# A change to a kernel

A Trainium2 kernel in Tile. Each change is traced through the code before it is run; then its result is given, and at the end why.

## The inputs

From the reference program:

~~~python
D_MODEL = 1024
BATCH = 1
SEQ = 512
DEPTH = 2
HEAD_DIM = 64
SB_HEADS = 4
DIL_HEADS = 4
HGRN_HEADS = 4
HGRN_DK = 128
HGRN_DV = 128
SB_WIDTH = SB_HEADS * HEAD_DIM
DIL_WIDTH = DIL_HEADS * HEAD_DIM
HGRN_WIDTH = HGRN_HEADS * HGRN_DV
HGRN_KDIM = HGRN_HEADS * HGRN_DK
MIX_WIDTH = SB_WIDTH + DIL_WIDTH + HGRN_WIDTH
IN_SPLITS = (SB_WIDTH, SB_WIDTH, SB_WIDTH, DIL_WIDTH, DIL_WIDTH, DIL_WIDTH, HGRN_KDIM, HGRN_KDIM, HGRN_WIDTH, HGRN_WIDTH)
IN_WIDTH = 3 * SB_WIDTH + 3 * DIL_WIDTH + 2 * HGRN_KDIM + 2 * HGRN_WIDTH
D_FF = 2816
QBLK = 128
HGRN_CHUNK = 64
DIL_PATTERNS = ((128, 1), (512, 4), (2048, 16))
ROPE_THETA = 10000.0
EPS = 1e-6
LB_FLOOR = 1e-30
NEG_BIG = -1e30
N_MOD = 9
HALF_STEP = 0.5
kernel_name = "hymba_style_sb_dilated_hgrn2_macaron_block"
_drawn_inputs = setup_inputs
def setup_inputs(seed: int = 0) -> dict:
    key = jax.random.key(seed)
    ks = jax.random.split(key, 16)
    def nrm(k, shape, scale):
        return jax.random.normal(k, shape, jnp.float32) * scale
    return {
        "x": nrm(ks[0], (BATCH, SEQ, D_MODEL), 1.0),
        "c": nrm(ks[1], (BATCH, D_MODEL), 1.0),
        "w_mod": nrm(ks[2], (DEPTH, D_MODEL, N_MOD * D_MODEL), D_MODEL ** -0.5),
        "b_mod": nrm(ks[3], (DEPTH, N_MOD * D_MODEL), 0.02),
        "ffn1_w_gate": nrm(ks[4], (DEPTH, D_MODEL, D_FF), D_MODEL ** -0.5),
        "ffn1_w_up": nrm(ks[5], (DEPTH, D_MODEL, D_FF), D_MODEL ** -0.5),
        "ffn1_w_down": nrm(ks[6], (DEPTH, D_FF, D_MODEL), D_FF ** -0.5),
        "w_in": nrm(ks[7], (DEPTH, D_MODEL, IN_WIDTH), D_MODEL ** -0.5),
        "w_out": nrm(ks[8], (DEPTH, MIX_WIDTH, D_MODEL), MIX_WIDTH ** -0.5),
        "q_norm_g": 1.0 + nrm(ks[9], (DEPTH, HEAD_DIM), 0.02),
        "k_norm_g": 1.0 + nrm(ks[10], (DEPTH, HEAD_DIM), 0.02),
        "hgrn_norm_g": 1.0 + nrm(ks[11], (DEPTH, HGRN_DV), 0.02),
        "hgrn_lb_logits": nrm(ks[12], (DEPTH, HGRN_KDIM), 0.5),
        "ffn2_w_gate": nrm(ks[13], (DEPTH, D_MODEL, D_FF), D_MODEL ** -0.5),
        "ffn2_w_up": nrm(ks[14], (DEPTH, D_MODEL, D_FF), D_MODEL ** -0.5),
        "ffn2_w_down": nrm(ks[15], (DEPTH, D_FF, D_MODEL), D_FF ** -0.5),
    }
def setup_inputs(seed=0):
    import zlib
    import numpy as np
    out = dict(_drawn_inputs(seed))
    spreads = {}
    factors = {'q_norm_g': 8.0, 'k_norm_g': 8.0, 'hgrn_norm_g': 6.767, 'hgrn_lb_logits': 6.372}
    for name, (base, spread) in spreads.items():
        noise = np.random.default_rng([zlib.crc32(name.encode()), seed]).standard_normal(out[name].shape)
        drawn = base * np.exp(spread * noise) if base else spread * noise
        out[name] = __import__('jax').numpy.asarray(drawn.astype(out[name].dtype))
    for name, factor in factors.items():
        out[name] = (out[name] * factor).astype(out[name].dtype)
    return out
~~~

## The kernel

This version passes the check below. Parts that the changes do not touch are left out, as marked.

~~~python
import heapq
from collections import deque
from functools import partial
import numpy as np
import concourse.bass as bass
import concourse.tile as tile
from concourse import mybir
from concourse._compat import with_exitstack
F32 = mybir.dt.float32
F32R = mybir.dt.float32r
U8 = mybir.dt.uint8
AF = mybir.ActivationFunctionType
ALU = mybir.AluOpType
P = 128
S = 512
D = 1024
ND = D // P
FF = 2816
NF = FF // P
DEPTH = 2
NT = S // P
HALF = S // 2
EPS = 1e-6
LB_FLOOR = 1e-30
NEG = -1e30
LN_SPLIT = 2.0 ** -40
# ... lines 27 to 37 stand in the diff
LANES = 4
CUTS = (range(5), range(5, 6))
TAKE = ((0, 2, 2, 1, 1, 1, 1, 1, 1, 1, 1), (0, 2, 1, 1, 1, 1, 1, 1, 1, 1, 1), (0, 1, 1, 1, 1, 1, 1, 1, 1, 1, 1), (0,) * 11)
# ... lines 41 to 43 left out
BU, BF, BH = -0.3, 0.35, (-0.5, 0.1)
BR = -0.15
BA = (-0.1, -0.1)
# ... lines 47 to 52 stand in the diff
_KEEP = ("head_mean", "cos", "sin", "dil")
def _constants():
    i = np.arange(P)
# ... lines 56 to 80 left out
class Engine:
    def __init__(self, flow, real, name):
        self.flow, self.real, self.name = flow, real, name
    def __getattr__(self, op):
        fn = getattr(self.real, op)
        def call(*args, **kw):
            ins = fn(*args, **kw)
# ... lines 88 to 94 left out
class Pool:
    def __init__(self, flow, pool, tag, shape, n):
        self.flow, self.pool, self.tag, self.shape, self.n = flow, pool, tag, shape, n
        self.free_at = [0.0] * n
    def get(self, dt=F32):
        assert self.free_at, self.tag
        t = self.pool.tile(self.shape, dt, tag=self.tag, name=self.tag)
        self.flow.ready[t.tensor.name] = heapq.heappop(self.free_at)
        self.flow.owner[t.tensor.name] = self
        return t
    def put(self, *tiles):
        for t in tiles:
            heapq.heappush(self.free_at, self.flow.used.get(t.tensor.name, 0.0))
    def room(self, n, spare):
        return len(self.free_at) >= n + spare
class Slots:
    def __init__(self, flow, pool, n):
        self.flow, self.pool, self.free_at = flow, pool, [0.0] * n
        self.open = {F32: [], F32R: []}
        self.parents = {}
    def whole(self, dt=F32R, name="u"):
        t0 = heapq.heappop(self.free_at)
        t = self.pool.tile([P, 2 * S], dt, tag="u", name=name)
        n = t.tensor.name
        self.parents[n] = t
        self.flow.halved.add(n)
        for i in range(2):
            self.flow.ready[n, i] = t0
        return t
    def get(self, dt=F32):
        if self.open[dt]:
            self.open[dt].sort(key=lambda h: h[0])
            _, t, i = self.open[dt].pop(0)
            self.flow.ready[t.tensor.name, i] = max(self.flow.ready[t.tensor.name, i], self.flow.used.get((t.tensor.name, i), 0.0))
        else:
            t, i = self.whole(dt), 0
            self.open[dt].append((self.flow.ready[t.tensor.name, 1], t, 1))
        return t[:, i * S:(i + 1) * S]
# ... lines 133 to 135 left out
    def put(self, *tiles):
        for t in tiles:
            n, used = t.tensor.name, self.flow.used
            for k in self.flow.keys(t):
                i = k[1]
                spot = self.open[t.dtype]
                other = [h for h in spot if h[1].tensor.name == n]
                if other:
                    spot.remove(other[0])
                    heapq.heappush(self.free_at, max(used.get((n, 0), 0.0), used.get((n, 1), 0.0)))
                else:
                    spot.append((used.get(k, 0.0), self.parents[n], i))
    def room(self, n, spare):
        one = len(self.open[F32]) if n == 1 else 0
# ... lines 150 to 160 stand in the diff
    def room(self, n, spare):
        return self.n + n <= self.most and len(self.slots.free_at) >= n + spare
class Step:
    __slots__ = ("engine", "deps", "need", "spare", "bias")
    def __init__(self, engine, *deps, need=(), spare=0, bias=None):
        self.engine, self.deps, self.need, self.spare, self.bias = engine, deps, need, spare, bias
class Flow:
    HOP = 0.3
    MARGIN = 0.65
    def __init__(self):
# ... lines 171 to 176 stand in the diff
            if op == "transpose":
                return 0.109
            if ins[0].dtype == F32R:
                return max(0.112, 0.0133 + n / 2400.0)
            return 2 * max(0.112, n / 1200.0)
        psum = any(a.space == bass.MemoryType.PSUM for a in [out, *ins])
        column = any(a.free_size() == 1 for a in ins)
        if eng == "ACT":
            return 0.18 + n * 0.00085 + 0.05 * column
        if eng == "DVE":
            if op == "tensor_reduce":
                n = ins[0].free_size()
            fast = op in ("tensor_copy", "tensor_scalar") and not psum
            return (0.2 if fast else 0.15) + n * (0.00053 if fast else 0.00108)
        if eng == "POOL":
            return 0.1 + n * (0.0011 if op == "tensor_scalar" else 0.0022)
        return 0.0
    def keys(self, a):
# ... lines 195 to 199 left out
        return tuple((n, i) for i in range(o // S, e // S + 1))
    def account(self, eng, op, out, ins):
        if eng == "SP":
# ... lines 203 to 208 left out
            self.clk["SP"] = start + size / 350e3
            end = self.clk["SP"] + 2.0
        else:
            t = self.clk[eng]
            for a in [out, *ins]:
# ... lines 214 to 220 stand in the diff
            for n in self.keys(a):
                self.used[n] = max(self.used.get(n, 0.0), end)
        for n in self.keys(out):
            self.used[n] = max(self.used.get(n, 0.0), end)
            self.ready[n] = max(end, self.ready.get(n, 0.0)) if eng == "PE" else end
            self.writer[n] = eng
    def spawn(self, gen, rank):
        self.serial += 1
        s = [rank, self.serial, gen, None]
        self.advance(s)
# ... lines 231 to 252 left out
    def run(self):
        while self.streams:
            best = None
            for s in self.streams:
# ... lines 257 to 263 left out
                key = (t + (0.35 * s[0] if bias is None else bias), s[0], s[1])
# ... lines 265 to 270 left out
def trunk(ctx, tc, x, c, w_mod, b_mod, f1g, f1u, f1d, w_in, w_out, qng, kng, hng, lbl, f2g, f2u, f2d, cf, out):
    nc = tc.nc
    F = Flow()
    V, A, G, T, Q, Q2 = (Engine(F, e, n) for e, n in (
        (nc.vector, "DVE"), (nc.scalar, "ACT"), (nc.gpsimd, "POOL"), (nc.tensor, "PE"), (nc.sync, "SP"),
        (nc.gpsimd, "SP")))
    def space(name, bufs, **kw):
        return ctx.enter_context(tc.tile_pool(name=name, bufs=bufs, **kw))
    const = space("const", 1)
    col = space("col", 16)
# ... lines 281 to 288 stand in the diff
        return col.tile([P, 8], F32, tag="c", name="c")[:, :w]
    def fixed(shape, dt, name):
        return const.tile(shape, dt, name=name)
    ident = fixed([P, P], F32, "ident")
    quads = fixed([P, P], F32, "quads")
    kept = fixed([P, sum(_CW[k] for k in _KEEP)], F32, "kept")
# ... lines 295 to 304 left out
    qg = fixed([P, DEPTH], F32, "qg")
    acc = fixed([P, D], F32, "acc")
    LB = [fixed([P, DEPTH * NT], F32, f"lb{n}") for n in "abcd"]
    lb_big = fixed([P, DEPTH * NT], U8, "lb_big")
    C, off, src = {}, 0, {}
    for k in _CF:
        src[k] = slice(off, off + _CW[k])
# ... lines 312 to 316 left out
    done = set()
    def when(*keys):
        return lambda: all(k in done for k in keys)
    def mod(l, j, d):
# ... lines 321 to 323 left out
        ps = B.get()
# ... lines 325 to 337 left out
    def opening():
        hs = [U.pair() for _ in range(ND)]
# ... lines 340 to 361 left out
        raw = [load(0)]
# ... lines 363 to 368 left out
        ps = B.get()
# ... lines 370 to 388 left out
        A.activation(r4, r4, AF.Ln, scale=1.0 / D, bias=eps_c)
        A.activation(r4, r4, AF.Exp, scale=-0.5)
# ... lines 391 to 414 left out
        for _ in bias_columns(0, tb):
            pass
        U.put(tb)
        ps = B.get()
# ... lines 419 to 438 left out
        def products(which, ds):
            for d in ds:
                for i in range(2):
                    triple(outs[2 * which + i], *part(ws[which], d, i), *hs[d], d == 0, d == ND - 1)
        def split(r, engine):
            ws.append([])
# ... lines 445 to 456 stand in the diff
        split(raw[0], V)
        modulate(1)
        split(raw[1], G)
# ... lines 460 to 474 left out
        products(1, (2, 3))
        shift_scale(3, sums)
        products(0, (4, 5))
# ... lines 478 to 484 stand in the diff
        products(1, (6, 7))
        release(ws[1])
        return hs, outs, [[tmp[k][:, :HALF], tmp[k + 4][:, :HALF], tmp[k][:, HALF:], tmp[k + 4][:, HALF:]]
# ... lines 488 to 513 left out
    def lower_bounds():
# ... lines 515 to 518 left out
        b, nb, c0, dl = LB
# ... lines 520 to 549 left out
        A.activation(c0, lb, AF.Ln, scale=-1.0, bias=1.0)
# ... lines 551 to 575 left out
    def plan():
        mods = [(l, j, q) for l, j in MODS for q in range(4)]
        def take(n):
            for _ in range(min(n, len(mods))):
                yield ("mod", *mods.pop(0))
        def through(l, j):
            while (l, j) in {m[:2] for m in mods}:
# ... lines 583 to 595 stand in the diff
                if last:
                    continue
                for name in PROJ.split(","):
                    c0 = COLUMNS[name] if name in COLUMNS else COLUMNS[name[0]] + 256 * int(name[1])
                    yield ("w", [(0, w_in[l, :, c0:c0 + 256], ND, 256)])
# ... lines 601 to 606 left out
    items = list(plan())
    weights = deque()
    mod_queue = deque()
    hold = []
    def background():
        while True:
            if not mod_queue:
                if "fed" in done:
                    return
                yield lambda: bool(mod_queue) or "fed" in done
# ... lines 617 to 631 stand in the diff
                V.tensor_reduce(part, acc.rearrange("p (b w) -> p b w", w=32), mybir.AxisListType.X, ALU.add,
                                apply_transpose=True)
                yield Step("PE", part, need=((B, 1),), bias=0.0)
                ps = B.get()
                T.matmul(ps[:, :32], quads, part, start=True, stop=True)
                yield Step("DVE", ps, bias=0.0)
                pv = ps[:, :32].rearrange("p (d r) -> p d r", r=4)
                for r in range(4):
                    rows = slice(32 * r, 32 * r + 32)
                    cols = slice(j * ND, (j + 1) * ND)
                    V.scalar_tensor_tensor(MOD[l][rows, cols], pv[rows, :, r], 0.5 if j in (2, 8) else 1.0,
                                           bcol[l][rows, cols], ALU.mult, ALU.add)
# ... lines 644 to 661 stand in the diff
            return BH[min(len(hold) - 1, 1)]
        return BF if weights else BU
    def feed():
# ... lines 665 to 727 stand in the diff
            yield lambda: bool(weights)
        return weights.popleft()
    def release(w):
        for parts in w:
            WS.put(*parts)
    def part(w, k, i=None):
        o = slice(0, 256) if i is None else slice(i * P, (i + 1) * P)
        return tuple(z[:, k % 4, o] for z in w[k // 4])
    def triple(ps, wh, wl, xh, xl, start, stop, skip=False):
# ... lines 737 to 748 stand in the diff
                z = t[:, o:o + S].rearrange("p (v f) -> p v f", v=2)
            else:
                i, j = a
                hi = hs[4 * j + k][0]
# ... lines 753 to 761 stand in the diff
            for k in range(4):
                wh, wl = quarter(q, k)
                xh, xl = rows(a, k)
                yield Step("PE", xl, wh, wl)
                triple(ps, wh, wl, xh, xl, begin and k == 0, k == 3, True)
            done.add((uid, n))
# ... lines 768 to 772 left out
        lo, hi = slice(0, HALF), slice(HALF, S)
# ... lines 774 to 804 left out
    def combine(phase, sums, quads4, sh):
# ... lines 806 to 809 left out
        for k in range(4):
# ... lines 811 to 814 left out
            for names in (("x5", "x6"), ("x3", "x7")):
# ... lines 816 to 839 left out
                A.copy(zv[:, :, 0], cv)
                yield Step("DVE", c, z)
                V.tensor_sub(zv[:, :, 1], cv, zv[:, :, 0])
                if n == "x7":
                    U.put(c, keep)
            U.put(*{id_(v): v for v in quads4[k]}.values())
# ... lines 846 to 853 stand in the diff
        for i, d in enumerate(order):
            yield when((phase, d, t))
            yield Step("ACT", X[d], bias=BA[t])
            A.activation(sq if i else ss, X[d][:, cs], AF.Square)
# ... lines 858 to 862 left out
        ps = B.get()
# ... lines 864 to 867 left out
        A.activation(r, r, AF.Exp, scale=-0.5)
# ... lines 869 to 880 left out
        for d in range(ND + 1):
            if d < ND:
# ... lines 883 to 889 left out
                A.activation(hs[d][0][:, cs], tmp[d % len(tmp)], AF.Identity, bias=mod(l, jsh, d))
            if d:
                e = d - 1
                hi, lo = hs[e]
                yield Step("DVE", hi, bias=BN[t])
# ... lines 895 to 906 stand in the diff
        return hs
    sums = {}
    def drop_h(hs):
        for h in hs:
            U.put(*h)
    def drop(ps):
        F.owner[ps.tensor.name].put(ps)
    def residual(phase, d, ps, l, jg, cs):
        if jg != 5 or not isinstance(phase, tuple):
            yield when(("mod", l, jg))
        yield Step("DVE", ps, bias=BR)
        V.scalar_tensor_tensor(X[d][:, cs], ps[:, cs], mod(l, jg, d), X[d][:, cs], ALU.mult, ALU.add)
        drop(ps)
        for t in range(2):
            if cs.start <= t * HALF and cs.stop >= (t + 1) * HALF:
                done.add((phase, d, t))
    FULL = slice(0, S)
    HALVES = (slice(0, HALF), slice(HALF, S))
    def dense(ps, w, i, acts):
        for k in range(len(acts)):
            wh, wl = part(w, k, i)
            yield Step("PE", acts[k][1], wh, wl)
            triple(ps, wh, wl, acts[k][0], acts[k][1], k == 0, k == len(acts) - 1)
    def first(phase, hs, pools, fins):
        ws, banks = [], []
        for t in range(2):
            for j in range(2):
                if t == 0:
                    ws.append((yield from next_weight()))
                    yield Step("PE", need=((pools[j], 2),))
                    banks.append([pools[j].get() for _ in range(2)])
                w = ws[j]
                for k in range(ND):
                    yield when(("h", phase, k, t))
                    yield Step("PE", hs[k][1], *part(w, k))
                    for i, ps in enumerate(banks[j]):
                        triple(ps[:, HALVES[t]], *part(w, k, i),
                               hs[k][0][:, HALVES[t]], hs[k][1][:, HALVES[t]], k == 0, k == ND - 1)
                if t:
                    release(w)
                    for i in range(2):
                        F.spawn(fins[j](i, banks[j][i]), 0)
        hold.clear()
    def ffn(phase, l, jsh, hs, last):
# ... lines 951 to 958 stand in the diff
                yield Step("ACT", ps, need=((U, 1),), spare=6)
                s = U.get()
                A.activation(s, ps, AF.Silu)
                M.put(ps)
                gates[f] = s
                done.add((phase, "g", f))
# ... lines 965 to 1007 left out
            for f in range(f0, f0 + n, 2):
                if f == 0 and phase == 0:
                    hs, outs, quads4 = opening()
# ... lines 1011 to 1023 left out
                if f in fast:
                    yield when((phase, "sums"))
                    for name, pools, fin in (("g", (M, M, B), gate_seven), ("u", (B, B, B), up_seven)):
                        w = yield from next_weight()
                        yield Step("PE", need=tuple((p, pools.count(p)) for p in (M, B) if p in pools))
                        banks = [p.get() for p in pools]
# ... lines 1030 to 1035 left out
                for pool, fin in ((M, gate_out), (B, up_out)):
                    w = yield from next_weight()
                    for i in range(2):
                        yield Step("PE", need=((pool, 1),))
                        ps = pool.get()
                        yield from dense(ps, w, i, hs)
                        F.spawn(fin(f + i, ps), 0)
                    release(w)
            final = f0 + n == NF
# ... lines 1045 to 1054 stand in the diff
                yield Step("PE", need=((M, 1),))
                ps = M.get()
                for k in range(n):
                    yield when(keys[k])
                    hi, lo = hid[k]
                    wh, wl = part(w, k, d % 2)
# ... lines 1061 to 1071 stand in the diff
                for t, cs in enumerate(HALVES):
                    for d in range(whole, ND):
                        if t == 0 and d % 2 == 0:
                            ws.append((yield from next_weight()))
                        w = ws[(d - whole) // 2]
                        yield from down(w, d, cs)
# ... lines 1078 to 1082 left out
    def last_next(l, jsh):
        return (l, 3) if jsh == 0 else (l + 1, 0)
    def to_hi(out_, in_, engines=("ACT", "DVE", "POOL")):
# ... lines 1086 to 1096 left out
    def mixer(phase, l, hs):
        b_l, nb_l, c0_l, dl_l = (v[:, l * NT:(l + 1) * NT] for v in LB)
        got = {}
        ys = {}
        def key(*k):
            return (phase, *k)
# ... lines 1103 to 1110 left out
        def proj_tok(name, fin):
            w = yield from next_weight()
            for t in range(NT):
                yield Step("PE", need=((M, 1),))
                ps = M.get()
                for k in range(ND):
                    wh, wl = part(w, k)
# ... lines 1118 to 1129 left out
        def out_split(scale):
            def fin(name, i, ps):
                yield Step("ACT", ps, need=((U, 2),), spare=RESERVE)
                hi, lo = U.get(F32R), U.get(F32R)
                if scale == 1.0:
                    A.copy(hi, ps)
                    yield Step("DVE", ps, hi)
                    V.tensor_sub(lo, ps, hi)
                else:
                    A.activation(hi, ps, AF.Copy, scale=scale)
                    yield Step("DVE", ps, hi)
                    V.scalar_tensor_tensor(lo, ps, scale, hi, ALU.mult, ALU.subtract)
                drop(ps)
# ... lines 1143 to 1148 stand in the diff
                got[name, t // 2] = (U.get(F32R), U.get(F32R))
                done.add(key(name, "slot", t // 2))
            else:
                yield when(key(name, "slot", t // 2))
                yield Step("ACT", ps)
            hi, lo = (z[:, (t % 2) * 256:(t % 2) * 256 + 256] for z in got[name, t // 2])
# ... lines 1155 to 1179 left out
        def gate(name, h, z):
# ... lines 1181 to 1183 left out
            s, e, a, kt = U.get(), U.get(), U.get(), U.get()
# ... lines 1185 to 1213 left out
        def hgrn(h):
# ... lines 1215 to 1296 left out
            kt = kd
# ... lines 1298 to 1326 left out
            o, sq = qe, U.get()
# ... lines 1328 to 1357 left out
        def attend(name, vname, h, wh, wl):
            hp, r = h // 2, 64 * (h % 2)
# ... lines 1360 to 1379 left out
            if got["left", name] == NT:
                for i in range(2):
                    U.put(*got[vname, i])
        def drop_qk(name, hp):
            got["qk", name, hp] = got.get(("qk", name, hp), 0) + 1
            if got["qk", name, hp] == 2:
                U.put(*got["q" + name, hp], *got["k" + name, hp])
# ... lines 1387 to 1395 stand in the diff
                kc, qc = slice(c_ * P, (c_ + 1) * P), slice(c_ * P, S)
                T.matmul(z, kh[:, kc], qh[:, qc], start=(c_ != 3), stop=False, skip_group_check=(c_ == 3))
                T.matmul(z, kh[:, kc], ql[:, qc], start=False, stop=False, skip_group_check=(c_ == 3))
                T.matmul(z, kl[:, kc], qh[:, qc], start=False, stop=False, skip_group_check=(c_ == 3))
                T.matmul(z[:, :P], ident_r, strict_r, start=False, stop=True, skip_group_check=(c_ == 3))
            drop_qk("a", hp)
# ... lines 1402 to 1404 left out
            order = (1, 2, 0)
# ... lines 1406 to 1420 left out
            wh, wl = [None] * 3, [None] * 3
# ... lines 1422 to 1442 left out
        def rotate(gcol, name):
            def fin(_, i, ps):
                yield Step("ACT", ps, need=((U, 3),), spare=RESERVE)
                raw, sq, sw = U.get(), U.get(), U.get()
                to_hi(raw, ps, ("ACT", "DVE"))
                A.activation(sq, ps, AF.Square)
                M.put(ps)
                yield Step("PE", sq, need=((B, 1),))
                pm = B.get()
                T.matmul(pm, C["head_mean"], sq, start=True, stop=True)
                yield Step("ACT", pm)
                A.activation(sq, pm, AF.Ln, bias=eps_c)
                A.activation(sq, sq, AF.Exp, scale=-0.5)
                B.put(pm)
                yield Step("DVE", sq, raw)
                V.scalar_tensor_tensor(raw, raw, gcol, sq, ALU.mult, ALU.mult)
                yield Step("POOL", raw)
                for b in range(4):
                    o, n = slice(32 * b, 32 * b + 32), slice(32 * (b ^ 1), 32 * (b ^ 1) + 32)
                    if b % 2:
                        G.tensor_scalar(sw[o], raw[n], 1.0, 0.0, ALU.mult, ALU.add)
                    else:
                        A.copy(sw[o], raw[n])
                yield Step("DVE", raw)
                V.tensor_mul(sq, raw, C["cos"])
                yield Step("DVE", sw)
# ... lines 1469 to 1474 stand in the diff
                yield Step("DVE", hi)
                V.tensor_sub(lo, sq, hi)
                U.put(sq)
                got[name, i] = (hi, lo)
                done.add(key(name, i))
            return fin
# ... lines 1481 to 1489 stand in the diff
                n = (i + 1) * P
                qc = slice(i * P, n)
                yield Step("PE", need=((B, 1),))
                s = B.get()
                T.matmul(s[:, :n], qh[:, qc], kh[:, :n], start=True, stop=False)
                T.matmul(s[:, :n], qh[:, qc], kl[:, :n], start=False, stop=False)
# ... lines 1496 to 1507 left out
            wh, wl = [None] * 3, [None] * 3
            for b, cs in ((1, (1, 3)), (2, (2,)), (0, (0,))):
# ... lines 1510 to 1512 left out
                for c_ in cs:
                    o = SEG[c_][1]
                    for i in range(c_, NT):
                        T.transpose(pt[:, o + (i - c_) * P:o + (i - c_ + 1) * P], part[i][:, c_ * P:(c_ + 1) * P], ident)
                yield Step("ACT", pt, need=((U, 2),))
                wh[b], wl[b] = U.get(F32R), U.get(F32R)
                A.copy(wh[b][:, :n], pt[:, :n])
                yield Step("DVE", wh[b])
                V.tensor_sub(wl[b][:, :n], pt[:, :n], wh[b][:, :n])
# ... lines 1522 to 1528 stand in the diff
            while True:
                if not tasks:
                    if over:
                        return
                    yield lambda: bool(tasks) or bool(over)
                    continue
                yield from tasks.popleft()
        for _ in range(LANES):
            F.spawn(lane(), 0)
# ... lines 1538 to 1544 stand in the diff
            kind, p = name[0], int(name[1]) if name[1].isdigit() else 0
            if kind == "i":
                yield from proj_tok(name, out_ih)
            elif kind == "v":
# ... lines 1549 to 1559 left out
        keys = [(key("ya", 0), key("ya", 1)), (key("ya", 2), key("ya", 3))] + [(key("yc", h),) for h in range(4)]
        def out_ac(w, d, ps, cs, stop, ks=range(6)):
            for k in ks:
                yield when(*keys[k])
                hi, lo = ys[names[k]]
                wh, wl = part(w, k, d % 2)
                yield Step("PE", lo, wh, wl)
                triple(ps[:, cs], wh, wl, hi[:, cs], lo[:, cs], k == 0, stop and k == 5)
        def out_b(w, d, ps, cs, start):
            for k in range(2):
                yield when(key("yb", 2 * k), key("yb", 2 * k + 1))
                hi, lo = ys["b", k]
                wh, wl = part(w, 4 * k + d // 2, d % 2)
                yield Step("PE", lo, wh, wl)
                triple(ps[:, cs], wh, wl, hi[:, cs], lo[:, cs], start and k == 0, k == 1)
        for d in range(0, ND - 2, 2):
            w = yield from next_weight()
            yield Step("PE", need=((M, 2),))
            banks = [M.get() for _ in range(2)]
# ... lines 1579 to 1586 left out
        order = (tuple(range(ND)), (ND - 2, ND - 1, *range(ND - 2)))
        nhs = start_norm(phase + 1, l, 6, order)
        for t, cs in enumerate(HALVES):
            for n, d in enumerate(order[t]):
# ... lines 1591 to 1597 left out
                F.spawn(residual(phase + 1, d, ps, l, 5, cs), 0)
                if t and n == 1:
                    release(w)
        release(wb)
        for n in names:
# ... lines 1603 to 1609 stand in the diff
        yield when((phase, d, 0), (phase, d, 1))
        yield Step("PE", X[d], need=((B, 1),))
        ps = B.get()
# ... lines 1613 to 1619 left out
    def main():
        hs = None
        phase = 0
        for l in range(DEPTH):
            nhs = yield from ffn(phase, l, 0, hs, False)
            hs = yield from mixer(phase + 1, l, nhs)
# ... lines 1626 to 1629 left out
            hs = yield from ffn(phase + 2, l, 6, hs, final)
# ... lines 1631 to 1636 left out
def kernel(**inputs):
# ... lines 1638 to 1641 left out
    for name, a in [(n, np.ascontiguousarray(inputs[n])) for n in _INS] + [("constants", _constants())]:
        arrays[f"in_{name}_dram"] = a
        args.append(nc.dram_tensor(f"in_{name}_dram", a.shape, mybir.dt.from_np(a.dtype), kind="ExternalInput").ap())
    args.append(nc.dram_tensor("out_0_dram", (1, S, D), F32, kind="ExternalOutput").ap())
# ... lines 1646 to 1649 left out
~~~

## The check

Each version is built for the chip and then run in the instruction-level simulator with its race detector on. The run must end, and the outputs must be finite and agree with the reference within bounds. A version can fail by a data race, a semaphore race, a deadlock, NaN or inf, wrong values, a read of memory that it has not written, or a refusal by the build. The simulator fills memory that was never written with NaN and refuses most reads of bytes that still belong to an earlier tile. Tile gives a tile its slot at its first write; tiles of one tag take their slots in the order in which the code first writes them, while other ready work may be reordered; a deadlock over slots is found when the kernel is built.

## Change 1, to the kernel above

~~~diff
--- before.py
+++ after.py
@@ -27,11 +27,11 @@
 LEVELS = (64, 32, 16, 8, 4, 2, 1)
 LN_EXP = "natural_log_exp_and_others"
 COLUMNS = {"qa": 0, "ka": 256, "va": 512, "qb": 768, "kb": 1024, "vb": 1280, "q": 1536, "f": 2048, "i": 2560, "g": 3072}
-SLOTS = 37
+SLOTS = 43
 RESERVE = 4
-RAW = 3
+RAW = (8, 6)
 HELD = (11, 11)
-GROUP = 6
+GROUPS = (6, 6, 6, 4)
 FAST = ((6, 8, 12, 14, 18, 20),) * 4
 PROJ = "f0,q0,g0,i0,qa,ka,va,f1,q1,g1,i1,qb,kb,vb"
 TASKS = "c0,c1,a0,a1,a2,a3,c2,c3,b0,b1,b2,b3"
@@ -47,6 +47,7 @@
 BN = (-0.15, -0.1)
 LATE = 2.0
 LOP = ((1, 2, 3), (1, 2, 3, 4, 5, 6, 7))
+SPANS = tuple((sum(GROUPS[:i]), n) for i, n in enumerate(GROUPS))
 _CF = ("ident", "quads", "head_mean", "neg_tri", "strict", "cos", "sin", "dil", "levels")
 _CW = {"ident": P, "quads": P, "head_mean": P, "neg_tri": P, "strict": P, "cos": S, "sin": S, "dil": S,
        "levels": 576}
@@ -150,11 +151,11 @@
         n += spare
         return 2 * len(self.free_at) + one >= n + (n % 2 if not one else 0)
 class Held:
-    def __init__(self, slots, most):
-        self.slots, self.most, self.n = slots, most, 0
+    def __init__(self, slots, most, dt, name):
+        self.slots, self.most, self.dt, self.name, self.n = slots, most, dt, name, 0
     def get(self):
         self.n += 1
-        return self.slots.whole(name="wt")
+        return self.slots.whole(self.dt, self.name)
     def put(self, *tiles):
         self.n -= len(tiles)
         self.slots.put(*tiles)
@@ -171,6 +172,7 @@
         self.clk = dict.fromkeys(("PE", "ACT", "DVE", "POOL", "SP"), 0.0)
         self.ready, self.used, self.writer, self.owner, self.halved = {}, {}, {}, {}, set()
         self.streams, self.serial = [], 0
+        self.cold = 0.0
     def cost(self, eng, op, out, ins):
         n = out.free_size()
         if eng == "PE":
@@ -214,7 +216,9 @@
                 for n in self.keys(a) if a.space != bass.MemoryType.DRAM else ():
                     if self.writer.get(n) != eng:
                         t = max(t, self.ready.get(n, 0.0))
-            t += self.cost(eng, op, out, ins)
+            if eng == "PE" and t - self.clk[eng] > 1.3:
+                self.cold = t + 3.2
+            t += self.cost(eng, op, out, ins) * (1.9 if eng == "PE" and t < self.cold and out.free_size() > 128 else 1.0)
             self.clk[eng] = t
             end = t + self.HOP
         for a in ins:
@@ -281,8 +285,8 @@
     colw = space("colw", 2)
     PS = bass.MemoryType.PSUM
     U = Slots(F, space("up", SLOTS), SLOTS)
-    WS = Held(U, HELD[0])
-    RW = Pool(F, space("wraw", RAW), "w", [P, 8, 256], RAW)
+    WS = Held(U, HELD[0], F32R, "wt")
+    RW = Held(U, RAW[0], F32, "w")
     M = Pool(F, space("psm", 2, space=PS), "m", [P, S], 2)
     B = Pool(F, space("psa", 6, space=PS), "a", [P, S], 6)
     def small(w=1):
@@ -445,12 +449,13 @@
             for h in range(2):
                 hi, lo = (WS.get().rearrange("p (k f) -> p k f", f=256) for _ in range(2))
                 ws[-1].append((hi, lo))
-                A.copy(hi, r[:, 4 * h:4 * h + 4])
-                engine.tensor_sub(lo, r[:, 4 * h:4 * h + 4], hi)
+                rv = by_block(r[h])
+                A.copy(hi, rv)
+                engine.tensor_sub(lo, rv, hi)
         row_products(0, PE_ROWS[0])
         shift_scale(0, sums)
         load_rows(3)
-        if RW.free_at:
+        if RW.room(2, 2):
             raws.append(load(2))
         Q.dma_start(quads, cf[:, src["quads"]])
         modulate(0)
@@ -478,7 +483,7 @@
         products(1, (4, 5))
         modulate(6)
         modulate(7)
-        RW.put(*raw[:2])
+        RW.put(*raw[0], *raw[1])
         U.put(junk)
         products(0, (6, 7))
         release(ws[0])
@@ -583,13 +588,12 @@
                 yield from take(1)
         for l in range(DEPTH):
             for wg, wu, wd, last in ((f1g, f1u, f1d, 0), (f2g, f2u, f2d, 1)):
-                for f0 in range(0, NF, GROUP):
-                    n = min(GROUP, NF - f0)
+                for f0, n in SPANS:
                     for f in range(f0, f0 + n, 2):
                         kind = "f" if f in FAST[2 * l + last] else "w"
                         yield from ((kind, [(0, w[l, :, f * P:(f + 2) * P], ND, 256)]) for w in (wg, wu))
                         yield from take(TAKE[2 * l + last][f // 2])
-                    if n < GROUP and not (l and last):
+                    if f0 + n == NF and not (l and last):
                         yield from through(l + last, 0 if last else 3)
                     for dd in range(0, ND, 2):
                         yield ("w", [(0, wd[l, f0 * P:(f0 + n) * P, dd * P:(dd + 2) * P], n, 256)])
@@ -617,15 +621,14 @@
                 continue
             item, r = mod_queue.popleft()
             _, l, j, q = item
-            rv = r.rearrange("p k f -> p (k f)").rearrange("p (k f) -> p k f", f=D)
             for k in range(2):
-                yield Step("DVE", r, bias=5.0 if hold else None)
+                yield Step("DVE", r[k], bias=5.0 if hold else None)
                 s = sc_c[:, 2 * q + k:2 * q + k + 1]
                 if q == 0 and k == 0:
-                    V.tensor_scalar(acc, rv[:, k], s, None, ALU.mult)
+                    V.tensor_scalar(acc, r[k], s, None, ALU.mult)
                 else:
-                    V.scalar_tensor_tensor(acc, rv[:, k], s, acc, ALU.mult, ALU.add)
-            RW.put(r)
+                    V.scalar_tensor_tensor(acc, r[k], s, acc, ALU.mult, ALU.add)
+                RW.put(r[k])
             if q == 3:
                 part = colw.tile([P, 32], F32, tag="p", name="p")
                 yield Step("DVE")
@@ -644,18 +647,30 @@
                 B.put(ps)
                 done.add(("mod", l, j))
     raws = deque()
+    def by_block(t):
+        return t.rearrange("p (k f) -> p k f", f=256)
+    def blocks_of(item):
+        return max(k0 + n * w // 256 for k0, _, n, w in item[1])
+    def slots_of(item):
+        return 2 if item[0] == "mod" else -(-blocks_of(item) // 4)
     def load(i):
-        r = RW.get()
         it = items[i]
-        rv = r.rearrange("p k f -> p (k f)")
-        if it[0] in "wf":
-            for k0, v, n, w in it[1]:
-                Q.dma_start(r[:, k0:k0 + n, :] if w == 256 else rv.rearrange("p (k f) -> p k f", f=w),
-                            v.rearrange("(k p) f -> p k f", p=P))
-        else:
+        r = [RW.get() for _ in range(slots_of(it))]
+        if it[0] == "mod":
             _, l, j, q = it
-            Q.dma_start(rv.rearrange("p (k f) -> p k f", f=D),
-                        w_mod[l, 2 * q * P:(2 * q + 2) * P, j * D:(j + 1) * D].rearrange("(k p) f -> p k f", p=P))
+            for k in range(2):
+                Q.dma_start(r[k], w_mod[l, (2 * q + k) * P:(2 * q + k + 1) * P, j * D:(j + 1) * D])
+            return r
+        for k0, v, n, w in it[1]:
+            if w == D:
+                for k in range(n):
+                    Q.dma_start(r[k], v[k * P:(k + 1) * P])
+                continue
+            for h in range(len(r)):
+                a, b = max(k0, 4 * h), min(k0 + n, 4 * h + 4)
+                if a < b:
+                    Q.dma_start(by_block(r[h])[:, a - 4 * h:b - 4 * h],
+                                v[(a - k0) * P:(b - k0) * P].rearrange("(k p) f -> p k f", p=P))
         return r
     def haste():
         if hold:
@@ -665,63 +680,62 @@
         nxt = 2 + len(raws)
         for i in range(2, len(items)):
             item = items[i]
-            if i >= nxt and not RW.free_at:
-                yield lambda: bool(RW.free_at)
-            while nxt < len(items) and RW.free_at:
+            if i >= nxt and not RW.room(slots_of(item), 0):
+                yield lambda: RW.room(slots_of(item), 0)
+            while nxt < len(items) and RW.room(slots_of(items[nxt]), 0):
                 raws.append(load(nxt))
                 nxt += 1
             r = raws.popleft()
+            if item[0] == "mod":
+                mod_queue.append((item, r))
+                continue
             if item[0] == "w":
-                nk = max(k0 + n * w // 256 for k0, _, n, w in item[1])
+                nk = blocks_of(item)
                 w = []
                 for k0 in range(0, nk, 4):
                     n = min(4, nk - k0)
-                    yield Step("ACT", r, need=((WS, 2),), bias=haste())
-                    hi, lo = (WS.get().rearrange("p (k f) -> p k f", f=256) for _ in range(2))
-                    A.copy(hi[:, :n], r[:, k0:k0 + n])
+                    t = r.pop(0)
+                    yield Step("ACT", t, need=((WS, 2),), bias=haste())
+                    hi, lo = (by_block(WS.get()) for _ in range(2))
+                    A.copy(hi[:, :n], by_block(t)[:, :n])
                     yield Step("DVE", hi, bias=haste())
-                    V.tensor_sub(lo[:, :n], r[:, k0:k0 + n], hi[:, :n])
+                    V.tensor_sub(lo[:, :n], by_block(t)[:, :n], hi[:, :n])
                     w.append((hi, lo))
-                weights.append(w)
-                if hold:
-                    hold.append(i)
-            elif item[0] == "f":
+                    RW.put(t)
+            else:
                 w = {}
-                r0, r1 = r[:, 0:4], r[:, 4:8]
+                r0, r1 = (by_block(t) for t in r)
                 c0, c1 = slice(0, P), slice(P, 2 * P)
-                yield Step("ACT", r, need=((WS, 2),), bias=haste())
-                w["a"] = hi, lo = [WS.get().rearrange("p (k f) -> p k f", f=P) for _ in range(2)]
-                A.copy(hi, r[:, :, c0])
-                yield Step("ACT", r, need=((WS, 1),), bias=haste())
+                yield Step("ACT", r0, need=((WS, 1),), bias=haste())
                 b = WS.get().rearrange("p (v k f) -> p v k f", v=2, f=P)
                 w["b"] = (b[:, 0], b[:, 1])
-                A.copy(b[:, 0], r1[:, :, c1])
+                A.copy(b[:, 0], r0[:, :, c0])
+                yield Step("ACT", r1, need=((WS, 2),), bias=haste())
+                w["a"] = hi, lo = [by_block(WS.get()) for _ in range(2)]
+                A.copy(hi, r1)
+                yield Step("DVE", b, bias=haste())
+                V.tensor_sub(b[:, 1], r0[:, :, c0], b[:, 0])
+                yield Step("DVE", r0, bias=haste())
+                V.tensor_add(r0[:, :, c0], r0[:, :, c0], r0[:, :, c1])
+                yield Step("DVE", r1, bias=haste())
+                V.tensor_add(r0[:, :, c1], r0[:, :, c1], r1[:, :, c1])
                 yield Step("DVE", hi, bias=haste())
-                V.tensor_sub(lo, r[:, :, c0], hi)
-                yield Step("DVE", r, bias=haste())
-                V.tensor_add(r0[:, :, c0], r0[:, :, c0], r0[:, :, c1])
-                yield Step("DVE", b, bias=haste())
-                V.tensor_sub(b[:, 1], r1[:, :, c1], b[:, 0])
-                yield Step("DVE", r, bias=haste())
-                V.tensor_add(r0[:, :, c1], r0[:, :, c1], r1[:, :, c1])
-                for n, rr in (("c", r0), ("d", r1)):
-                    yield Step("ACT", r, need=((WS, 2),), bias=haste())
-                    w[n] = hi, lo = [WS.get().rearrange("p (k f) -> p k f", f=256) for _ in range(2)]
+                V.tensor_sub(lo, r1, hi)
+                for n, rr, t in (("c", r0, r[0]), ("d", r1, r[1])):
+                    yield Step("ACT", rr, need=((WS, 2),), bias=haste())
+                    w[n] = hi, lo = [by_block(WS.get()) for _ in range(2)]
                     A.copy(hi, rr)
                     if n == "c":
-                        yield Step("DVE", r, bias=haste())
+                        yield Step("DVE", r1, bias=haste())
                         V.tensor_add(r1[:, :, c1], r0[:, :, c0], r1[:, :, c1])
-                        yield Step("DVE", r, bias=haste())
+                        yield Step("DVE", r1, bias=haste())
                         V.tensor_add(r1[:, :, c0], r1[:, :, c1], r1[:, :, c0])
                     yield Step("DVE", hi, bias=haste())
                     V.tensor_sub(lo, rr, hi)
-                weights.append(w)
-                if hold:
-                    hold.append(i)
-            elif item[0] == "mod":
-                mod_queue.append((item, r))
-                continue
-            RW.put(r)
+                    RW.put(t)
+            weights.append(w)
+            if hold:
+                hold.append(i)
         done.add("fed")
     def next_weight():
         if not weights:
@@ -737,12 +751,12 @@
         T.matmul(ps, wh, xh, start=start, stop=False, skip_group_check=skip)
         T.matmul(ps, wh, xl, start=False, stop=False, skip_group_check=skip)
         T.matmul(ps, wl, xh, start=False, stop=stop, skip_group_check=skip)
-    QUARTER = {"w11": ("a", 0, 0), "w21": ("a", 4, 0), "w22": ("b", 0, 0), "t1": ("c", 0, 0), "t3": ("c", 0, P),
-               "t4": ("d", 0, 0), "t2": ("d", 0, P)}
+    QUARTER = {"w11": ("b", 0), "w21": ("a", 0), "w22": ("a", P), "t1": ("c", 0), "t3": ("c", P), "t4": ("d", 0),
+               "t2": ("d", P)}
     def seven(w, hs, sums, banks, uid):
         def quarter(name, k):
-            n, k0, o = QUARTER[name]
-            return tuple(z[:, k0 + k, o:o + P] for z in w[n])
+            n, o = QUARTER[name]
+            return tuple(z[:, k, o:o + P] for z in w[n])
         def rows(a, k):
             if isinstance(a, str):
                 t, o = sums[a][k]
@@ -753,9 +767,9 @@
                 z = U.parents[hi.tensor.name].rearrange("p (v f) -> p v f", v=2)[:, :, i * HALF:(i + 1) * HALF]
             return z[:, 0], z[:, 1]
         for n, a, q, bank, begin, after, free in (
-                (1, (0, 0), "w11", 0, True, (), ""), (5, "x5", "t1", 2, True, (), ""), (6, "x6", "t2", 0, False, ("s1",), ""),
-                (2, (0, 1), "w21", 1, True, (), "a"), (7, "x7", "t3", 0, False, ("s2",), "c"),
-                (3, "x3", "w22", 2, False, ("s5",), "b"), (4, (1, 1), "t4", 0, False, ("s7",), "d")):
+                (1, (0, 0), "w11", 0, True, (), "b"), (5, "x5", "t1", 2, True, (), ""), (6, "x6", "t2", 0, False, ("s1",), ""),
+                (2, (0, 1), "w21", 1, True, (), ""), (7, "x7", "t3", 0, False, ("s2",), "c"),
+                (3, "x3", "w22", 2, False, ("s5",), "a"), (4, (1, 1), "t4", 0, False, ("s7",), "d")):
             if after:
                 yield when(*((uid, z) for z in after))
             ps = banks[bank][:, :HALF]
@@ -846,8 +860,10 @@
         done.add((phase, "sums"))
     def id_(v):
         return tuple(F.keys(v))
-    def norm(phase, l, jsh, t, hs, order, quads4):
+    def norm(phase, l, jsh, t, hs, order, quads4, after):
         cs = slice(t * HALF, (t + 1) * HALF)
+        if after:
+            yield when(after)
         yield Step("ACT", need=((U, 1),))
         w = U.get()
         ss, sq = w[:, :HALF], w[:, HALF:]
@@ -895,12 +911,12 @@
                 V.scalar_tensor_tensor(lo[:, cs], tmp[e % len(tmp)], mod(l, jsh, e), hi[:, cs], ALU.add, ALU.subtract)
                 done.add(("h", phase, e, t))
         U.put(w, *w2)
-    def start_norm(phase, l, jsh, orders=(tuple(range(ND)),) * 2):
+    def start_norm(phase, l, jsh, orders=(tuple(range(ND)),) * 2, after=None):
         hs = [None] * ND
         hold.append(phase)
         quads4 = None if jsh == 3 else [[None] * 4 for _ in range(4)]
         for t in range(2):
-            F.spawn(norm(phase, l, jsh, t, hs, orders[t], quads4), 0)
+            F.spawn(norm(phase, l, jsh, t, hs, orders[t], quads4, after), 0)
         if quads4:
             sums[phase] = {}
             F.spawn(combine(phase, sums[phase], quads4, (l, jsh)), 0)
@@ -951,8 +967,7 @@
         jg = jsh + 2
         nhs = None
         fast = FAST[2 * l + (jsh > 0)]
-        for f0 in range(0, NF, GROUP):
-            n = min(GROUP, NF - f0)
+        for f0, n in SPANS:
             hid = [None] * n
             gates = {}
             def gate_out(f, ps):
@@ -1045,10 +1060,13 @@
             keys = [(phase, "hid", f) for f in range(f0, f0 + n)]
             if final:
                 drop_h(hs)
-                yield when(*keys)
-                A.real.preload_act_table_set(LN_EXP)
+                def begin():
+                    yield when(*keys)
+                    A.real.preload_act_table_set(LN_EXP)
+                    done.add((phase, "table"))
+                F.spawn(begin(), 0)
                 if not last:
-                    nhs = start_norm(phase + 1, *last_next(l, jsh))
+                    nhs = start_norm(phase + 1, *last_next(l, jsh), after=(phase, "table"))
             key = phase + 1 if final else (phase, f0)
             def down(w, d, cs):
                 yield when(keys[0])
@@ -1061,11 +1079,27 @@
                     yield Step("PE", lo, wh, wl)
                     triple(ps[:, cs], wh, wl, hi[:, cs], lo[:, cs], k == 0, k == n - 1)
                 F.spawn(residual(key, d, ps, l, jg, cs), 0)
+            def down_two(w, cuts):
+                yield Step("PE", need=((M, 2),))
+                banks = [M.get() for _ in range(2)]
+                for ks in cuts:
+                    for d, ps in enumerate(banks):
+                        for k in ks:
+                            yield when(keys[k])
+                            hi, lo = hid[k]
+                            wh, wl = part(w, k, d)
+                            yield Step("PE", lo, wh, wl)
+                            triple(ps, wh, wl, hi, lo, k == 0, k == n - 1)
+                        if ks[-1] == n - 1:
+                            F.spawn(residual(key, d, ps, l, jg, FULL), 0)
             whole = ND if not final or last else ND - 4
             for d in range(0, whole, 2):
                 w = yield from next_weight()
-                for i in range(2):
-                    yield from down(w, d + i, FULL)
+                if d == 0:
+                    yield from down_two(w, (range(n - 2), range(n - 2, n)))
+                else:
+                    for i in range(2):
+                        yield from down(w, d + i, FULL)
                 release(w)
             if whole < ND:
                 ws = []
@@ -1143,6 +1177,23 @@
                 got[name, i] = (hi, lo)
                 done.add(key(name, i))
             return fin
+        def halves_of_keys(name, hp, src, first):
+            tiles = [U.whole(name="k") for _ in range(2)]
+            for j, t in enumerate(tiles):
+                G.memset(t[64 - 64 * j:128 - 64 * j].bitcast(F32), 0.0)
+            for j, t in enumerate(tiles):
+                o = slice(64 * j, 64 * j + 64)
+                first(t[o, :S], src[o])
+            for j, t in enumerate(tiles):
+                o = slice(64 * j, 64 * j + 64)
+                yield Step("DVE", src, t)
+                V.tensor_sub(t[o, S:], src[o], t[o, :S])
+            got[name, hp] = tiles
+        def out_keys(name, i, ps):
+            yield Step("ACT", ps, need=((U, 4),), spare=RESERVE)
+            yield from halves_of_keys(name, i, ps, A.copy)
+            drop(ps)
+            done.add(key(name, i))
         def out_tok(name, t, ps):
             if t % 2 == 0:
                 yield Step("ACT", ps, need=((U, 2),), spare=RESERVE)
@@ -1387,9 +1438,10 @@
         def stick(h):
             hp, r = h // 2, 64 * (h % 2)
             yield when(key("qa", hp), key("ka", hp), *(key("va", t) for t in range(NT)))
-            qh, ql = (z[r:r + 64] for z in got["qa", hp])
-            kh, kl = (z[r:r + 64] for z in got["ka", hp])
-            yield Step("PE", got["qa", hp][1], got["ka", hp][1], need=((B, 3), (U, 11)))
+            qh, ql = got["qa", hp]
+            kt = got["ka", hp][h % 2]
+            kh, kl = kt[:, :S], kt[:, S:]
+            yield Step("PE", ql, kt, need=((B, 3), (U, 11)))
             zs = [B.get() for _ in range(3)]
             for c_ in (1, 3, 2, 0):
                 z = seg(zs, c_)
@@ -1469,6 +1521,12 @@
                 V.tensor_mul(sw, sw, C["sin"])
                 V.tensor_add(sq, sq, sw)
                 U.put(raw, sw)
+                if name == "kb":
+                    yield Step("ACT", sq, need=((U, 4),))
+                    yield from halves_of_keys(name, i, sq, to_hi)
+                    U.put(sq)
+                    done.add(key(name, i))
+                    return
                 yield Step("ACT", sq, need=((U, 2),))
                 hi, lo = U.get(F32R), U.get(F32R)
                 to_hi(hi, sq)
@@ -1481,9 +1539,10 @@
         def dilated(h):
             hp, r = h // 2, 64 * (h % 2)
             yield when(key("qb", hp), key("kb", hp), *(key("vb", t) for t in range(NT)))
-            qh, ql = (z[r:r + 64] for z in got["qb", hp])
-            kh, kl = (z[r:r + 64] for z in got["kb", hp])
-            yield Step("PE", got["qb", hp][1], got["kb", hp][1], need=((U, 9),))
+            qh, ql = got["qb", hp]
+            kt = got["kb", hp][h % 2]
+            kh, kl = kt[:, :S], kt[:, S:]
+            yield Step("PE", ql, kt, need=((U, 9),))
             sm = [U.get() for _ in range(3)]
             part = {3: sm[0], 2: sm[1][:, :384], 0: sm[1][:, 384:], 1: sm[2][:, :256]}
             for i in (3, 2, 1, 0):
@@ -1522,7 +1581,7 @@
                 B.put(pt)
             U.put(*sm)
             yield from attend("b", "vb", h, wh, wl)
-        WS.most = HELD[1]
+        WS.most, RW.most = HELD[1], RAW[1]
         tasks = deque()
         over = []
         def lane():
@@ -1538,7 +1597,7 @@
         kinds = {"c": hgrn, "a": stick, "b": dilated}
         tasks.extend(kinds[t[0]](int(t[1])) for t in TASKS.split(","))
         yield from first(phase, hs, (M, B), (partial(gate, "f"), partial(out_raw, "q")))
-        fins = {"qa": out_split(0.125), "ka": out_split(1.0), "qb": rotate(qg[:, l:l + 1], "qb"),
+        fins = {"qa": out_split(0.125), "ka": out_keys, "qb": rotate(qg[:, l:l + 1], "qb"),
                 "kb": rotate(par[:, 12 + l:13 + l], "kb")}
         seen = {"f0", "q0"}
         for name in PROJ.split(",")[2:]:
@@ -1603,7 +1662,7 @@
             U.put(*ys[n])
         for k in range(2):
             U.put(*ys["b", k])
-        WS.most = HELD[0]
+        WS.most, RW.most = HELD[0], RAW[0]
         return nhs
     ov = out.rearrange("b (t p) d -> p (b t) d", p=P)
     def store(phase, d):
~~~

### Trace

1. The diff in order:
   - `SLOTS` 37→43, `RAW` 3→(8, 6), `GROUPS` and `SPANS`.
   - `Held` gains dtype and name. `account` gains a cold factor, which affects emission order.
   - The raw weight pool becomes `Held(U, ...)` with tag "u".
   - `opening` reads `r[h]`.
   - `plan` uses `SPANS`.
   - `background` reads and frees per row block.
   - `load` and `feed` are rewritten, and `QUARTER` and the free letters in `seven` follow.
   - `norm` takes `after`, and `begin()` is spawned for the table.
   - `down_two` takes two M banks.
   - Keys become two zero-padded whole tiles per pair, and `stick` and `dilated` read 128 rows.
   - `RW.most` switches with `WS.most`.

2. Space. A "u" slot is [P, 1024] of 4 bytes, 4096 B. Before: 37*4096 + 3*8192 = 151552 + 24576 = 176128 B. After: 43*4096 = 176128 B. The growth is zero bytes and PSUM pools stay at 2 + 6 banks.

3. Is bookkeeping right for an F32 whole tile? `Slots.put` visits both halves. The first half appends to `open[t.dtype]`; the second finds `other`, removes it and pushes one slot back. `Held.n` falls by one per tile passed. `RW.put(*raw[0], *raw[1])` returns the four tiles of two two-slot items.

4. Loads by hand. `blocks_of` for a 1024-row weight is 8, so two slots: h=0 copies blocks 0:4, h=1 copies 4:8 into local 0:4. A down weight with n=6 takes h=0 rows 0:512 and h=1 `a, b = 4, 6`, local 0:2. The last group has n=4 and takes one slot. `feed` pops one tile per four blocks: k0=0 has n=4, k0=4 has n=2, so only written blocks are read. An entry of width D with two row blocks counts 8 blocks; `r[k]` holds 1024 columns, which is blocks 4k to 4k+3, the index `4 * k + d // 2` expects. A mod item puts rows `(2*q+k)*P` in `r[k]`, and `background` frees it after its multiply.

5. Group arithmetic. `SPANS` is (0,6), (6,6), (12,6), (18,4), the same as the old loop over 22 with step 6. `f0 + n == NF` holds only for (18,4), where `n < GROUP` held. Plan and consumer still agree on order.

6. Fast weights. Does the reordering read modified raw data? `b[:, 0]` copies r0 c0 and `b[:, 1]` subtracts before `r0[:, :, c0]` is overwritten. `hi` copies r1, and `lo` subtracts it before the "c" pass changes r1. The r0 additions yield w11+w12 and w12+w22, as before. The "c" pass forms r1 c1, then r1 c0 from it, before `r[0]` is freed. "d" then splits r1. Old w21 was blocks 4..7 of c0; new "a" is all of r1, with w21 at 0 and w22 at P. Old w11 is now "b". All match.

7. Are weight parts freed too early in `seven`? Product order is 1,5,6,2,7,3,4. "b" is read only in product 1 and freed there. "a" is read in 2 and 3 and freed at 3. "c" is read in 5 and 7 and freed at 7. "d" is read in 6 and 4 and freed at 4. The freeing statement is left out, but it already handled a "b" of the same two-view shape.

8. Table load. Could a norm's Ln be issued before the preload? `norm` waits on `when(after)` with `after=(phase, "table")`, added to `done` after `preload_act_table_set`. `begin` waits on all hid keys, so every Silu has already been emitted. The Trainium skill's ScalarE page gives strict FIFO for that queue. Copies between them need no anchor function. In the last ffn, `begin` is spawned with no norm and nothing else depends on it.

9. `down_two`. M has two banks and `need=((M, 2),)` waits for both. It then waits on hid keys while holding them; can a producer need M? The gate streams of this group obtained their M banks earlier in the same ffn generator, and both must be returned before two are free. Up streams use B. For n=6 the cuts are 0..3 then 4,5; for n=4, 0,1 then 2,3. Start occurs at k=0 and stop at n-1, each bank carrying one group, so interleaving the two banks clears no other group's bits. The spawned residual covers d=0 and d=1 with `FULL`, marking both halves.

10. Keys. For j=0 the memset covers rows 64:128 across all 1024 columns; for j=1, rows 0:64. The copy writes rows 64j:64j+64 of `:S`, and the subtraction writes `S:` on those rows. Every byte is written before the matmul: `done.add(key(name, i))` follows all emissions. The query tiles are full 128-row outputs and finite, so the other head's rows contribute q*0 = 0. Starts are 0 or 64; the subtraction's inputs share their start quadrant; GpSimd touches SBUF only. The memset uses a same-width F32 view of an F32R tile, giving exact zeros. Whether the builder objects to that view is not shown.

11. Key room and release. `need=((U, 4),)` demands two whole slots, precisely what two `U.whole` calls pop. `drop_qk` puts two whole tiles, pushing two slots. `stick` uses `got["ka", hp][h % 2]`, and `ka` is released only after both heads have read it.

12. Slot pressure. Could raw tiles starve everything? Mixer limits are 11 + 6 = 17 of 43, leaving 26; before, 37 - 11 = 26 too. Four key pairs now take 8 slots instead of 4. `stick` asks for 11 halves, six slots. Query pairs (4), keys (8) and value pairs (4) sum to 16, leaving 10 less the `hs` and `ys` tiles still held and the recurrent-head tiles, whose counts are left out. In ffn, limits are 11 + 8 = 19, leaving 24 against 26 before; eight hs slots and six hid slots fit, plus sums. Emission waits through `room`, including raw loads, but an all-streams wait cannot be excluded by printed lines. No printed cycle appears.

13. In `opening` the optional third load asks for two slots and leaves two beyond them. Its other gets are left out, so this remains a small uncertainty.

14. Weighing. Data flow, indices and releases close. Remaining hazards are slot starvation from the shared pool and the build's view of the zeroed F32R rows. The riskiest new access is the 128-row matmul on padded keys, closed by `G.memset(t[64 - 64 * j:128 - 64 * j].bitcast(F32), 0.0)`. The forecast is a pass, with deadlock the leading alternative.

Verdict before the run: it passes the check (chance of passing: 77 in 100).

### Result

The version passed the check.

## Why change 1 passed

A near version was refused by the build:

~~~text
AssertionError: memset: ap has dtype dt.float32r, which MEMSET cannot write (the compiler back end fails NEFF generation with NCC_IXCG864, an ISA check); memset a float32 bitcast of the access pattern instead, ap.bitcast(dt.float32), which fills it with the constant's float32 bits (a float32r matmul truncates the low 12 mantissa bits of whatever the tile holds)
  line 237, in advance: s[3] = next(s[2])
  line 1194, in out_keys: yield from halves_of_keys(name, i, ps, A.copy)
  line 1183, in halves_of_keys: G.memset(t[64 - 64 * j:128 - 64 * j], 0.0)
  line 88, in call: ins = fn(*args, **kw)
~~~

From that version to this one:

~~~diff
--- before.py
+++ after.py
@@ -1181,5 +1181,5 @@
             tiles = [U.whole(name="k") for _ in range(2)]
             for j, t in enumerate(tiles):
-                G.memset(t[64 - 64 * j:128 - 64 * j], 0.0)
+                G.memset(t[64 - 64 * j:128 - 64 * j].bitcast(F32), 0.0)
             for j, t in enumerate(tiles):
                 o = slice(64 * j, 64 * j + 64)
~~~

Each head's keys used to be a 64-row slice, `z[r:r + 64]`. `stick` and `dilated` now contract over all 128 rows of a whole tile, so the 64 rows that belong to the other head must be zero, or its products enter the scores.

Only one line writes those rows: `G.memset(t[64 - 64 * j:128 - 64 * j].bitcast(F32), 0.0)`. For j=0 it fills rows 64 to 127, for j=1 rows 0 to 63, across all 1024 columns, covering both the high and the low half. `first(...)` and `V.tensor_sub` fill the other 64 rows. `done.add(key(name, i))` comes after both, so Tile sees every writer before the matmul that reads. Query rows of the other head are finite, and finite times zero adds nothing.

`U.whole(name="k")` gives a tile of the default dtype F32R. The near version filled it directly, and the build stopped in `out_keys`: "ap has dtype dt.float32r, which MEMSET cannot write". The two versions differ only in `.bitcast(F32)`. The rule that decides the case comes from that message, which also says that the view is filled with the constant's float32 bits; for 0.0 these are zeros, so the truncation that it mentions loses nothing. The message says that the compiler back end would refuse the form too; that was not run.

On a chip. No chip run of this version is shown, and a pass in the simulator leaves that open.

The trace in hindsight. The forecast was right. Step 10 decided it: it traced the zeroed rows, both written halves and the order before the matmul, and step 14 named the `bitcast(F32)` line as the one that closes the riskiest access. Step 8 names the wrong page: the ScalarE page does not state the strict FIFO of that queue, while the skill's PSUM and TensorE pages do, so its conclusion stands.

Step 10 left open "Whether the builder objects to that view is not shown". The pass settles that for the bitcast view, and the near run shows that the builder does object without it. The pass also settles the starvation doubts of steps 12 and 13 for this build. Step 7 rested on the left-out freeing statement, step 9 partly on left-out gate code, and steps 12 and 13 on left-out slot uses.

To carry over. When a change zero-pads a float32r tile so that a matmul can read all its rows, check that the padding is written before the first read and that the memset takes a float32 bitcast of the access pattern, since MEMSET cannot write float32r.
